# A change to a kernel

A Trainium2 kernel in Tile for eight cores. Each change is traced through the code before it is run; then its result is given, and at the end why.

## The inputs

From the reference program:

~~~python
D_MODEL = 1024
BATCH = 1
SEQ = 512
DEPTH = 1
N_BRANCH = 4
BRANCH_WIDTH = D_MODEL // 4
HEAD_DIM = 64
N_HEADS_SB = BRANCH_WIDTH // HEAD_DIM
N_HEADS_FOX = BRANCH_WIDTH // HEAD_DIM
D_CONV_A = BRANCH_WIDTH
D_SB = N_HEADS_SB * HEAD_DIM
D_FOX = N_HEADS_FOX * HEAD_DIM
D_CONF = BRANCH_WIDTH
CONV_A_WIDTH = 3
CONF_WIDTH = 31
Q_BLOCK = 128
D_IN_PROJ = 3 * D_CONV_A + 3 * D_SB + 3 * D_FOX + N_HEADS_FOX + 2 * D_CONF
N_GROUPS = 4
EXPERTS_PER_GROUP = 8
N_EXPERTS = N_GROUPS * EXPERTS_PER_GROUP
TOP_K_IN_GROUP = 2
D_EXPERT = D_MODEL // 4
EPS = 1e-6
kernel_name = "hybrid_gated_mixers_hmoe"
_drawn_inputs = setup_float32
def setup_float32(seed: int = 0) -> dict:
    key = jax.random.key(0)
    ks = jax.random.split(key, 24)
    f32 = jnp.float32
    def nrm(k, shape, fan_in):
        return jax.random.normal(k, shape, f32) * (fan_in ** -0.5)
    def gain(k, shape):
        return 1.0 + 0.02 * jax.random.normal(k, shape, f32)
    def small(k, shape):
        return 0.02 * jax.random.normal(k, shape, f32)
    return {
        "x": jax.random.normal(ks[0], (BATCH, SEQ, D_MODEL), f32),
        "mix_norm_g": gain(ks[1], (DEPTH, D_MODEL)),
        "w_in": nrm(ks[2], (DEPTH, D_MODEL, D_IN_PROJ), D_MODEL),
        "b_forget": jax.random.uniform(ks[3], (DEPTH, N_HEADS_FOX), f32, 1.0, 5.0),
        "conv_a_w": nrm(ks[4], (DEPTH, CONV_A_WIDTH, D_CONV_A), CONV_A_WIDTH),
        "conf_dw_w": nrm(ks[5], (DEPTH, CONF_WIDTH, D_CONF), CONF_WIDTH),
        "conf_dw_b": small(ks[6], (DEPTH, D_CONF)),
        "conf_ln_g": gain(ks[7], (DEPTH, D_CONF)),
        "conf_ln_b": small(ks[8], (DEPTH, D_CONF)),
        "w_branch": nrm(ks[9], (DEPTH, N_BRANCH, BRANCH_WIDTH, D_MODEL), BRANCH_WIDTH),
        "w_gate": nrm(ks[10], (DEPTH, N_BRANCH, D_MODEL, D_MODEL), D_MODEL),
        "b_gate": small(ks[11], (DEPTH, N_BRANCH, D_MODEL)),
        "w_out": nrm(ks[12], (DEPTH, D_MODEL, D_MODEL), D_MODEL),
        "ffn_norm_g": gain(ks[13], (DEPTH, D_MODEL)),
        "w_router_group": nrm(ks[14], (DEPTH, D_MODEL, N_GROUPS), D_MODEL),
        "w_router_expert": nrm(ks[15], (DEPTH, D_MODEL, N_GROUPS, EXPERTS_PER_GROUP), D_MODEL),
        "w_expert_gate": nrm(ks[16], (DEPTH, N_EXPERTS, D_MODEL, D_EXPERT), D_MODEL),
        "w_expert_up": nrm(ks[17], (DEPTH, N_EXPERTS, D_MODEL, D_EXPERT), D_MODEL),
        "w_expert_down": nrm(ks[18], (DEPTH, N_EXPERTS, D_EXPERT, D_MODEL), D_EXPERT),
        "final_norm_g": gain(ks[19], (D_MODEL,)),
    }
def setup_float32(seed=0):
    import zlib
    import numpy as np
    out = dict(_drawn_inputs(seed))
    spreads = {}
    factors = {'conf_dw_b': 2.875,
     'conf_ln_g': 4.015,
     'conf_ln_b': 11.432,
     'b_gate': 5.959,
     'final_norm_g': 7.978,
     'ffn_norm_g': 3.2}
    for name, (base, spread) in spreads.items():
        noise = np.random.default_rng([zlib.crc32(name.encode()), seed]).standard_normal(out[name].shape)
        drawn = base * np.exp(spread * noise) if base else spread * noise
        out[name] = __import__('jax').numpy.asarray(drawn.astype(out[name].dtype))
    for name, factor in factors.items():
        out[name] = (out[name] * factor).astype(out[name].dtype)
    return out
def setup_inputs():
    return {k: jnp.asarray(v).astype(jnp.bfloat16) for k, v in setup_float32(0).items()}
~~~

## The kernel

This version passes the check below.

~~~python
import numpy as np
import ml_dtypes
import concourse.bass as bass
import concourse.tile as tile
from concourse import mybir
from concourse.kernels.custom_comms.mesh import tile_mesh_allgather_device, tile_mesh_alltoall_device
BF = mybir.dt.bfloat16
F32 = mybir.dt.float32
FH = mybir.dt.float16
I32 = mybir.dt.int32
U16 = mybir.dt.uint16
A = mybir.ActivationFunctionType
OP = mybir.AluOpType
AX = mybir.AxisListType
RG = [list(range(8))]
EPS = 1e-6
NEG = -1.0e30
def input_shard_spec():
    ax = ("core_a", "core_b", "hbm")
    return {
        "w_gate": (None, None, None, ax),
        "b_gate": (None, None, ax),
        "w_branch": (None, None, None, ax),
        "conv_a_w": (None, None, ax),
        "conf_dw_w": (None, None, ax),
        "conf_dw_b": (None, ax),
        "conf_ln_g": (None, ax),
        "conf_ln_b": (None, ax),
        "w_expert_gate": (None, ax, None, None),
        "w_expert_up": (None, ax, None, None),
        "w_expert_down": (None, ax, None, None),
    }
def _tables():
    i = np.arange(128)
    bf = ml_dtypes.bfloat16
    ident = np.eye(128, dtype=np.float32)
    cb = np.concatenate([
        (i[:, None] < i[None, :]).astype(np.float32),
        np.where(i[None, :] > i[:, None], NEG, 0.0),
        (i[:, None] % 32 == np.arange(32)[None, :]).astype(np.float32),
        (i[:, None] < np.arange(64)[None, :]).astype(np.float32),
        np.ones((128, 128), np.float32),
    ], axis=1).astype(bf)
    cf = np.concatenate([
        ident,
        (i[:, None] % 64 == i[None, :] % 64).astype(np.float32),
        i[:, None].astype(np.float32),
        (i[:, None] % 32 == i[None, :] % 32).astype(np.float32),
    ], axis=1).astype(np.float32)
    pcb = np.zeros((8, 128, 576), np.float32)
    pcf = np.zeros((8, 128, 4), np.float32)
    for c in range(8):
        sb = 1.0 if c < 4 else 0.0
        fx = 1.0 - sb
        pcb[c, :, 0:128] = -sb * (i[:, None] >= i[None, :])
        pcb[c, :, 128:256] = -sb
        pcb[c, :, 256:384] = np.where(i[:, None] >= i[None, :], NEG, 0.0) if c < 4 else np.where(i[:, None] > i[None, :], NEG, 0.0)
        pcb[c, :, 384:448] = fx
        pcb[c, :, 448 + 64:576] = sb
        pcf[c, :, 0] = sb
        pcf[c, :, 1] = fx
        pcf[c, :, 2] = -fx
    return ident.astype(bf), cb, cf, pcb.astype(bf), pcf
def kernel(tc, ins, outs):
    nc = tc.nc
    out = outs[0]
    ident_np, cb_np, cf_np, pcb_np, pcf_np = _tables()
    t_ident = nc.inline_tensor(ident_np, name="tab_ident")
    t_cb = nc.inline_tensor(cb_np, name="tab_cb")
    t_cf = nc.inline_tensor(cf_np, name="tab_cf")
    t_pcb = nc.inline_tensor(pcb_np, name="tab_pcb")
    t_pcf = nc.inline_tensor(pcf_np, name="tab_pcf")
    xall_d = nc.dram_tensor("xall_d", [512, 1024], BF)
    eng = mybir.EngineType
    with tc.manual_schedule(engines={eng.PE, eng.Activation, eng.DVE, eng.SP}), tc.tile_pool(name="sb", bufs=1) as sb, tc.tile_pool(name="rot", bufs=6) as rot, tc.psum_pool(name="ps", bufs=1) as ps, \
            tc.psum_pool(name="psr", bufs=4) as psr:
        def mm_tile(dt=F32, shape=(128, 512)):
            return psr.tile(list(shape), dt, tag="mm", name="mm")
        def z_tile(b, dt=F32):
            return ps.tile([128, 512], dt, name=f"z{b}", tag=f"z{b}")
        ALIAS = {"yex": "wgt", "x2Tf": "sp0", "xg0": "xsa", "psend0": "xT", "psend1": "wcat", "recv0": "yall", "recv1": "prt", "oall0": "wo"}
        def S(shape, dt, name):
            return sb.tile(shape, dt, name=name, tag=ALIAS.get(name, name))
        def T(shape, dt, name):
            return rot.tile(shape, dt, name=name, tag="tmp")
        mult, add, sub = OP.mult, OP.add, OP.subtract
        V, G, C, PE = nc.vector, nc.gpsimd, nc.scalar, nc.tensor
        warm = S([128, 512], BF, "warm")
        V.memset(warm[:], 0.0)
        wcat = S([128, 8, 384], BF, "wcat")
        V.memset(wcat[:, :, 129:160], 0.0)
        xsa = S([128, 4, 1024], BF, "xsa")
        for t in range(0, 4, 2):
            nc.sync.dma_start(out=xsa[:, t:t + 2, :], in_=ins["x"][0, t * 128:(t + 2) * 128, :].rearrange("(t p) d -> p t d", p=128))
        xs = [xsa[:, t, :] for t in range(4)]
        ident = S([128, 128], BF, "ident")
        C.dma_start(out=ident[:], in_=t_ident[:])
        gm = S([128, 8], BF, "gm")
        C.dma_start(out=gm[:], in_=ins["mix_norm_g"][0].rearrange("(k p) -> p k", p=128))
        C.preload_act_table_set("natural_log_exp_and_others")
        pid = nc.sync.partition_id()
        w2 = ins["w_in"][0]
        hd = pid % 4
        base = (pid // 4) * 768 + hd * 64 + 768
        def wload(dst, src):
            nc.sync.dma_start(out=dst, in_=src)
        wload(wcat[:, :, 256:288], w2[:, bass.ds(pid * 32 + 2308, 32)].rearrange("(k p) c -> p k c", p=128))
        wload(wcat[:, :, 288:320], w2[:, bass.ds(pid * 32 + 2564, 32)].rearrange("(k p) c -> p k c", p=128))
        wload(wcat[:, :, 320:352], w2[:, bass.ds(pid * 32, 32)].rearrange("(k p) c -> p k c", p=128))
        wload(wcat[:, :, 352:384], w2[:, bass.ds(pid * 32 + 512, 32)].rearrange("(k p) c -> p k c", p=128))
        wload(wcat[:, :, 128:129], w2[:, bass.ds(hd + 2304, 1)].rearrange("(k p) c -> p k c", p=128))
        wload(wcat[:, :, 160:192], w2[:, bass.ds(pid * 32 + 256, 32)].rearrange("(k p) c -> p k c", p=128))
        wload(wcat[:, :, 192:256], w2[:, bass.ds(base + 512, 64)].rearrange("(k p) c -> p k c", p=128))
        wload(wcat[:, :, 0:64], w2[:, bass.ds(base, 64)].rearrange("(k p) c -> p k c", p=128))
        wload(wcat[:, :, 64:128], w2[:, bass.ds(base + 256, 64)].rearrange("(k p) c -> p k c", p=128))
        ph = S([128, 4], F32, "ph")
        G.memset(ph[:], -0.5)
        u4 = S([128, 544], FH, "u4")
        G.memset(u4[:], 0.0)
        dd = S([33, 512], BF, "dd")
        G.memset(dd[:], 0.0)
        bfg = S([1, 1], BF, "bfg")
        nc.sync.dma_start(out=bfg[:], in_=ins["b_forget"][0:1, bass.ds(hd, 1)])
        pcb = S([128, 576], BF, "pcb")
        nc.sync.dma_start(out=pcb[:], in_=t_pcb[bass.ds(pid, 1)].rearrange("a p f -> (a p) f"))
        pcf = S([128, 4], F32, "pcf")
        nc.sync.dma_start(out=pcf[:], in_=t_pcf[bass.ds(pid, 1)].rearrange("a p f -> (a p) f"))
        cdw = S([128, 8], BF, "cdw")
        G.memset(cdw[:], 0.0)
        for j in range(4):
            m = 8 if j < 3 else 7
            G.dma_start(out=cdw[32 * j:32 * j + 32, 0:m], in_=ins["conf_dw_w"][0, j::4, :].rearrange("m c -> c m"))
        cb = S([128, 480], BF, "cb")
        G.dma_start(out=cb[:], in_=t_cb[:])
        cfr = S([1, 96], BF, "cfr")
        for i, nm in enumerate(("conf_dw_b", "conf_ln_g", "conf_ln_b")):
            G.dma_start(out=cfr[:, i * 32:(i + 1) * 32], in_=ins[nm][0:1, :])
        caw = S([128, 3], BF, "caw")
        G.dma_start(out=caw[64:96, :], in_=ins["conv_a_w"][0].rearrange("w c -> c w"))
        cf = S([128, 385], F32, "cf")
        G.dma_start(out=cf[:], in_=t_cf[:])
        bgt = S([128, 4], BF, "bgt")
        G.dma_start(out=bgt[:], in_=ins["b_gate"][0].rearrange("g p -> p g"))
        wgt = S([128, 4, 8, 128], BF, "wgt")
        for g in range(4):
            nc.sync.dma_start(out=wgt[:, g], in_=ins["w_gate"][0, g].rearrange("(k p) f -> p k f", p=128))
        wbr = S([128, 8, 128], BF, "wbr")
        nc.sync.dma_start(out=wbr[64:96, :, :], in_=ins["w_branch"][0, 0].rearrange("(r p) f -> p r f", p=32))
        nc.sync.dma_start(out=wbr[0:64, 0:4, :], in_=ins["w_branch"][0, 1].rearrange("(h p) f -> p h f", p=64))
        nc.sync.dma_start(out=wbr[0:64, 4:8, :], in_=ins["w_branch"][0, 2].rearrange("(h p) f -> p h f", p=64))
        nc.sync.dma_start(out=wbr[96:128, :, :], in_=ins["w_branch"][0, 3].rearrange("(r p) f -> p r f", p=32))
        wo = S([128, 8, 1024], BF, "wo")
        for q in range(4):
            nc.sync.dma_start(out=wo[:, 2 * q:2 * q + 2, :], in_=ins["w_out"][0, 256 * q:256 * q + 256, :].rearrange("(k p) f -> p k f", p=128))
        xo = S([128, 512], BF, "xo")
        for n in range(2):
            nc.sync.dma_start(out=xo[64 * n:64 * n + 64, :], in_=ins["x"][0, bass.ds(pid * 64, 64), n * 512:(n + 1) * 512])
        g2 = S([128, 512], BF, "g2")
        for n in range(2):
            nc.sync.dma_start(out=g2[64 * n:64 * n + 64, :], in_=ins["ffn_norm_g"][0:1, n * 512:(n + 1) * 512].broadcast_to([64, 512]))
        g3 = S([128, 256], BF, "g3")
        for q in range(4):
            nc.sync.dma_start(out=g3[32 * q:32 * q + 32, :], in_=ins["final_norm_g"][q * 256:(q + 1) * 256].unsqueeze(0).broadcast_to([32, 256]))
        wrb = S([128, 8, 36], BF, "wrb")
        for n in range(2):
            nc.sync.dma_start(out=wrb[:, 4 * n:4 * n + 4, 0:4], in_=ins["w_router_group"][0, n * 512:(n + 1) * 512, :].rearrange("(p j) g -> p j g", j=4))
            nc.sync.dma_start(out=wrb[:, 4 * n:4 * n + 4, 4:36], in_=ins["w_router_expert"][0, n * 512:(n + 1) * 512].rearrange("(p j) g e -> p j (g e)", j=4))
        weg = S([128, 4, 8, 256], BF, "weg")
        weu = S([128, 4, 8, 256], BF, "weu")
        wed = S([128, 4, 2, 1024], BF, "wed")
        def load_expert(e):
            nc.sync.dma_start(out=weg[:, e], in_=ins["w_expert_gate"][0, e].rearrange("(k p) f -> p k f", p=128))
            nc.sync.dma_start(out=weu[:, e], in_=ins["w_expert_up"][0, e].rearrange("(k p) f -> p k f", p=128))
            nc.sync.dma_start(out=wed[:, e], in_=ins["w_expert_down"][0, e].rearrange("(k p) f -> p k f", p=128))
        for e in range(3):
            load_expert(e)
        identf = cf[:, 0:128]
        pairm = cf[:, 128:256]
        iop = cf[:, 256:257]
        quadm = cf[:, 257:385]
        msk01 = cb[:, 0:128]
        mqk = cb[:, 128:256]
        oh32 = cb[:, 256:288]
        tri64 = cb[0:64, 288:352]
        onesb = cb[:, 352:480]
        negtri = pcb[:, 0:128]
        negone = pcb[:, 128:256]
        madd = pcb[:, 256:384]
        ones1 = S([1, 512], F32, "ones1")
        G.memset(ones1[:], 1.0)
        acx = S([128, 514], FH, "acx")
        G.memset(acx[64:96, 0:2], 0.0)
        rstm = S([64, 4, 8], F32, "rstm")
        G.memset(rstm[:], 1.0)
        G.memset(rstm[:, :, 0:1], 0.0)
        epst = S([128, 1], F32, "epst")
        V.memset(epst[:], EPS)
        scr = S([128, 1], F32, "scr")
        def table_for(func, after):
            C.activation(scr[0:1, :], after, func)
        def warm_pe(b, n):
            wps = z_tile(b)
            for i in range(n):
                PE.matmul(wps[:], lhsT=warm[:, 0:128], rhs=warm[:], start=True, stop=True)
        tokf = S([128, 512], FH, "tokf")
        G.iota(tokf[:], pattern=[[1, 512]], base=0, channel_multiplier=0, allow_small_or_imprecise_dtypes=True)
        def rsq(dst, src, n):
            G.tensor_tensor(dst, src, ph[:, 0:n], op=OP.pow)
        warm_pe(3, 24)
        ssq = S([128, 4], F32, "ssq")
        lnr = S([128, 4], F32, "lnr")
        rcol = S([128, 4], F32, "rcol")
        dgr = S([128, 4, 128], FH, "dgr")
        gmf = S([128, 8], F32, "gmf")
        xps = [mm_tile() for k in range(4)] + [z_tile(k) for k in range(4)]
        for t in range(4):
            junk = T([128, 1024], BF, f"junk{t}")
            if t % 2 == 0:
                C.activation(junk[:], xs[t], A.Square, accum_out=ssq[:, t:t + 1])
            else:
                V.scalar_tensor_tensor(junk[:], xs[t], 1.0, xs[t], op0=mult, op1=mult, accum_out=ssq[:, t:t + 1])
                t0 = t - 1
                C.activation(lnr[:, t0:t0 + 2], ssq[:, t0:t0 + 2], A.Ln, scale=1.0 / 1024, bias=epst[:])
                C.activation(rcol[:, t0:t0 + 2], lnr[:, t0:t0 + 2], A.Exp, scale=-0.5)
                for tt in (t0, t0 + 1):
                    V.tensor_scalar_mul(dgr[:, tt, :], ident[:], rcol[:, tt:tt + 1])
                    for k in range(8):
                        PE.matmul(xps[k][:, tt * 128:(tt + 1) * 128], lhsT=xs[tt][:, k * 128:(k + 1) * 128], rhs=dgr[:, tt, :], start=True, stop=True)
                if t == 1:
                    V.tensor_copy(gmf[:], gm[:])
        table_for(A.Tanh, rcol[0:1, 3:4])
        ident16 = S([128, 128], FH, "ident16")
        G.tensor_copy(ident16[:], ident[:])
        xT = S([128, 8, 512], FH, "xT")
        for k in range(8):
            if k in (0, 2, 4, 6, 7):
                C.activation(xT[:, k, :], xps[k][:], A.Copy, scale=gmf[:, k:k + 1])
            else:
                V.tensor_scalar_mul(xT[:, k, :], xps[k][:], gmf[:, k:k + 1])
        def proj(c0):
            p = mm_tile()
            for k in range(8):
                PE.matmul(p[:], lhsT=wcat[:, k, c0:c0 + 128], rhs=xT[:, k, :], start=(k == 0), stop=(k == 7))
            return p
        cdwf = S([128, 8], F32, "cdwf")
        G.tensor_scalar_mul(cdwf[:], cdw[:], 0.5)
        dgw = S([128, 8, 32], FH, "dgw")
        G.tensor_mul(dgw[:], cdwf[:].unsqueeze(2).to_broadcast([128, 8, 32]), oh32.unsqueeze(1).to_broadcast([128, 8, 32]))
        dga = S([128, 3, 32], FH, "dga")
        G.tensor_mul(dga[64:96], caw[64:96, :].unsqueeze(2).to_broadcast([32, 3, 32]), oh32[64:96, :].unsqueeze(1).to_broadcast([32, 3, 32]))
        pu = proj(256)
        p2 = proj(128)
        p1 = proj(0)
        tg = T([32, 512], FH, "tg")
        C.activation(tg[:], pu[32:64, :], A.Tanh, scale=0.5)
        table_for(A.Softplus, tg[0:1, 0:1])
        V.scalar_tensor_tensor(u4[0:32, 32:544], tg[:], 1.0, pu[0:32, :], op0=add, op1=mult)
        for j in (1, 2, 3):
            e_ = G if j == 3 else V
            e_.tensor_copy(u4[32 * j:32 * j + 32, 32 - j:544 - j], u4[0:32, 32:544])
        ax = T([128, 512], FH, "ax")
        C.activation(ax[64:96, :], pu[64:96, :], A.Copy)
        V.tensor_mul(acx[64:96, 2:514], pu[96:128, :], ax[64:96, :])
        bfgn = S([1, 1], F32, "bfgn")
        G.tensor_scalar_mul(bfgn[:], bfg[:], -1.0)
        spf = S([1, 512], F32, "spf")
        C.activation(spf[:], p2[0:1, :], A.Softplus, scale=-1.0, bias=bfgn[:])
        vT = S([64, 512], FH, "vT")
        C.activation(vT[:], p2[64:128, :], A.Copy)
        ab = S([128, 512], FH, "ab")
        C.activation(ab[64:96, :], p2[32:64, :], A.Copy)
        drow = S([1, 512], F32, "drow")
        V.tensor_tensor_scan(drow[:], ones1[:], spf[:], 0.0, mult, add)
        qT = S([64, 512], FH, "qT")
        kT = S([64, 512], FH, "kT")
        C.activation(qT[:], p1[0:64, :], A.Copy, scale=0.125)
        V.tensor_copy(kT[:], p1[64:128, :])
        V.tensor_copy(dd[0:1, :], drow[:])
        V.tensor_sub(dd[32:33, :], drow[:], dd[0:1, :])
        cps = mm_tile()
        PE.matmul(cps[:, 128:192], lhsT=onesb[0:1, :], rhs=cfr[:, 32:96], start=True, stop=True)
        for t in range(4):
            for m in range(8):
                PE.matmul(cps[:, t * 32:(t + 1) * 32], lhsT=u4[:, 2 + 4 * m + t * 128:130 + 4 * m + t * 128], rhs=dgw[:, m, :], start=(m == 0), stop=False)
            PE.matmul(cps[:, t * 32:(t + 1) * 32], lhsT=onesb[0:1, :], rhs=cfr[:, 0:32], start=False, stop=True)
        zs, sp = [], []
        for b in range(4):
            z = z_tile(b)
            q0 = b * 128
            w = 512 - q0
            PE.matmul(z[:, 0:w], lhsT=kT[:, q0:q0 + 128], rhs=qT[:, q0:512], start=True, stop=False, skip_group_check=True)
            zs.append(z)
        gb = S([128, 64], F32, "gb")
        ucT = S([128, 4, 32], F32, "ucT")
        usq = S([128, 4, 32], F32, "usq")
        cpv = cps[:, 0:128].rearrange("p (t c) -> p t c", t=4)
        st = S([128, 4, 2], F32, "st")
        C.activation(usq[:], cpv, A.Square)
        V.tensor_reduce(st[:, :, 0:1].rearrange("p t o -> p (t o)"), cpv, axis=AX.X, op=add)
        V.tensor_reduce(st[:, :, 1:2].rearrange("p t o -> p (t o)"), usq[:], axis=AX.X, op=add)
        sta = S([128, 8, 8], F32, "sta")
        tile_mesh_allgather_device(tc, sta[:], st[:].rearrange("p t s -> p (t s)"), "R p f -> S p R f", replica_groups=RG)
        V.tensor_copy(ucT[:], cpv)
        V.tensor_scalar_mul(gb[:], cps[:, 128:192], 0.5)
        for b in range(4):
            w = 512 - b * 128
            s = S([128, 512], FH, f"sp{b}")
            C.activation(s[:, 0:w], zs[b][:, 0:w], A.Softplus)
            G.tensor_mul(s[:, 0:128], s[:, 0:128], msk01)
            sp.append(s)
        table_for(A.Exp, sp[3][0:1, 0:1])
        mcol = S([128, 4], F32, "mcol")
        dgm = S([128, 4, 128], BF, "dgm")
        pm_ = [mm_tile() for b in range(4)]
        for b in range(4):
            w = 128 * (b + 1)
            PE.matmul(pm_[b][:, 0:w], lhsT=qT[:, b * 128:(b + 1) * 128], rhs=kT[:, 0:w], start=True, stop=False, skip_group_check=True)
            PE.matmul(pm_[b][:, b * 128:w], lhsT=ident[:], rhs=mqk, start=False, stop=False, skip_group_check=True)
        for b in range(4):
            w = 128 * (b + 1)
            PE.matmul(pm_[b][:, 0:w], lhsT=onesb[0:33, :], rhs=dd[:, 0:w], start=False, stop=True, skip_group_check=True)
            V.reduce_max(mcol[:, b:b + 1], pm_[b][:, 0:w], axis=AX.X)
            V.tensor_scalar(dgm[:, b, :], ident[:], mcol[:, b:b + 1], pcf[:, 2:3], op0=mult, op1=mult)
        dps = mm_tile()
        for b in range(4):
            PE.matmul(dps[:, b:b + 1], lhsT=drow[:, b * 128:(b + 1) * 128], rhs=pcf[0:1, 1:2], start=True, stop=True)
        dcol = S([128, 4], F32, "dcol")
        V.tensor_copy(dcol[:], dps[:, 0:4])
        vaug = S([128, 4, 65], FH, "vaug")
        G.tensor_copy(vaug[:, :, 64:65].rearrange("p b o -> p (b o)"), pcf[:, 1:2].to_broadcast([128, 4]))
        vps = mm_tile(FH)
        for b in range(4):
            PE.transpose(vps[:, b * 64:(b + 1) * 64], vT[:, b * 128:(b + 1) * 128], ident16[0:64, 0:64])
        V.tensor_copy(vaug[:, :, 0:64], vps[:, 0:256].rearrange("p (b c) -> p b c", b=4))
        for b in range(4):
            z = zs[b]
            w = 512 - b * 128
            PE.matmul(z[:, 0:128], lhsT=ident[:], rhs=madd, start=False, stop=False, skip_group_check=True)
            for b2 in range(b + 1, 4):
                w2_ = 512 - b2 * 128
                PE.matmul(z[:, w - w2_:w], lhsT=negone, rhs=sp[b2][:, 0:w2_], start=False, stop=False, skip_group_check=True)
            PE.matmul(z[:, 0:w], lhsT=negtri, rhs=sp[b][:, 0:w], start=False, stop=False, skip_group_check=True)
        wts = []
        for b in range(4):
            z = zs[b]
            w = 512 - b * 128
            for i in range(b, 4):
                PE.matmul(z[:, (i - b) * 128:(i - b + 1) * 128], lhsT=onesb, rhs=dgm[:, i, :], start=False, stop=(i == 3), skip_group_check=True)
            wt = S([128, 512], FH, f"wt{b}")
            C.activation(wt[:, 0:w], z[:, 0:w], A.Exp, bias=dcol[:, b:b + 1])
            wts.append(wt)
        cap = mm_tile()
        for w in range(3):
            PE.matmul(cap[64:96, :], lhsT=dga[64:96, w, :], rhs=acx[64:96, w:w + 512], start=(w == 0), stop=(w == 2), tile_position=(64, 64))
        ysend = S([128, 512], FH, "ysend")
        sts = S([128, 4, 2], F32, "sts")
        V.tensor_reduce(sts[:].rearrange("p t s -> p (t s)"), sta[:].rearrange("p r f -> p f r"), axis=AX.X, op=add)
        nmu = S([128, 4], F32, "nmu")
        V.tensor_scalar_mul(nmu[:], sts[:, :, 0], -1.0 / 256)
        mu2 = S([128, 4], F32, "mu2")
        V.tensor_mul(mu2[:], nmu[:], nmu[:])
        var = S([128, 4], F32, "var")
        V.scalar_tensor_tensor(var[:], sts[:, :, 1], 1.0 / 256, mu2[:], op0=mult, op1=sub)
        V.tensor_scalar(var[:], var[:], 0.0, EPS, op0=OP.max, op1=add)
        rs0 = S([128, 4], F32, "rs0")
        rsq(rs0[:], var[:], 4)
        V.tensor_add(ucT[:], ucT[:], nmu[:].unsqueeze(2).to_broadcast([128, 4, 32]))
        V.tensor_mul(ucT[:], ucT[:], gb[:, 0:32].unsqueeze(1).to_broadcast([128, 4, 32]))
        V.tensor_mul(ysend[64:96, :], cap[64:96, :], ab[64:96, :])
        V.tensor_mul(ucT[:], ucT[:], rs0[:].unsqueeze(2).to_broadcast([128, 4, 32]))
        V.tensor_add(ucT[:], ucT[:], gb[:, 32:64].unsqueeze(1).to_broadcast([128, 4, 32]))
        sl = S([128, 4, 32], F32, "sl")
        C.activation(sl[:], ucT[:], A.Tanh)
        bgh = S([128, 4], F32, "bgh")
        G.tensor_scalar_mul(bgh[:], bgt[:], 0.5)
        th = []
        def gate(g, p):
            for k in range(8):
                PE.matmul(p[:], lhsT=wgt[:, g, k, :], rhs=xT[:, k, :], start=(k == 0), stop=(k == 7))
            thg = S([128, 512], FH, f"th{g}")
            C.activation(thg[:], p[:], A.Tanh, scale=0.5, bias=bgh[:, g:g + 1])
            th.append(thg)
        yq = mm_tile()
        yqv = yq[:].rearrange("p (b c) -> p b c", b=4)
        for i in range(4):
            for b in range(i + 1):
                PE.matmul(yqv[:, i, 0:65], lhsT=wts[b][:, (i - b) * 128:(i - b + 1) * 128], rhs=vaug[:, b, :], start=(b == 0), stop=(b == i))
        rq = S([128, 4], F32, "rq")
        V.tensor_scalar_add(rq[:], yqv[:, :, 64], pcf[:, 0:1])
        V.reciprocal(rq[:], rq[:])
        yh = S([128, 4, 64], FH, "yh")
        V.tensor_mul(yh[:], yqv[:, :, 0:64], rq[:].unsqueeze(2).to_broadcast([128, 4, 64]))
        yc = S([128, 4, 32], FH, "yc")
        V.scalar_tensor_tensor(yc[:], sl[:], 1.0, ucT[:], op0=add, op1=mult)
        gate(0, z_tile(0))
        yt = mm_tile(FH)
        for i in range(4):
            PE.transpose(yt[0:64, i * 128:(i + 1) * 128], yh[:, i, :], ident16[:])
        V.tensor_copy(ysend[0:64, :], yt[0:64, :])
        ytc = mm_tile()
        for t in range(4):
            PE.matmul(ytc[96:128, t * 128:(t + 1) * 128], lhsT=yc[:, t, :], rhs=ident16[:], start=True, stop=True, tile_position=(0, 96))
        V.tensor_copy(ysend[96:128, :], ytc[96:128, :])
        yall = S([128, 8, 512], FH, "yall")
        tile_mesh_allgather_device(tc, yall[:], ysend[:], "R p f -> S p R f", replica_groups=RG)
        for g in range(1, 4):
            gate(g, z_tile(g))
        pb_ = [z_tile(0), mm_tile(), mm_tile(), mm_tile()]
        for i in range(8):
            PE.matmul(pb_[0][:], lhsT=wbr[64:96, i, :], rhs=yall[64:96, i, :], start=(i == 0), stop=(i == 7), tile_position=(64, 0))
            PE.matmul(pb_[3][:], lhsT=wbr[96:128, i, :], rhs=yall[96:128, i, :], start=(i == 0), stop=(i == 7), tile_position=(96, 0))
        for i in range(8):
            PE.matmul(pb_[1 + i // 4][:], lhsT=wbr[0:64, i, :], rhs=yall[0:64, i, :], start=(i % 4 == 0), stop=(i % 4 == 3), tile_position=(0, 0))
        prt = S([128, 4, 512], FH, "prt")
        for g in (0, 3, 1, 2):
            V.scalar_tensor_tensor(prt[:, g, :], th[g][:], 1.0, pb_[g][:], op0=add, op1=mult)
        V.tensor_add(prt[:, 0, :], prt[:, 0, :], prt[:, 3, :])
        V.tensor_add(prt[:, 1, :], prt[:, 1, :], prt[:, 2, :])
        hT = S([128, 8, 64], FH, "hT")
        V.tensor_add(hT[:].rearrange("p s t -> p (s t)"), prt[:, 0, :], prt[:, 1, :])
        hall = S([128, 8, 64], FH, "hall")
        tile_mesh_alltoall_device(tc, hall[:], hT[:], replica_groups=RG)
        po = mm_tile()
        for r in range(8):
            for n in range(2):
                PE.matmul(po[64 * n:64 * n + 64, :], lhsT=hall[:, r, :], rhs=wo[:, r, n * 512:(n + 1) * 512], start=(r == 0), stop=(r == 7), tile_position=(0, 64 * n), skip_group_check=True)
        x2 = S([128, 512], F32, "x2")
        V.scalar_tensor_tensor(x2[:], po[:], 0.5, xo[:], op0=mult, op1=add)
        xr = S([128, 2, 256], F32, "xr")
        for h in range(2):
            for q in range(4):
                nc.sync.dma_start(out=xr[32 * q:32 * q + 32, h, :], in_=x2[64 * (q // 2) + 32 * h:64 * (q // 2) + 32 * h + 32, (q % 2) * 256:(q % 2) * 256 + 256])
        for tl in (weg, weu, wed):
            V.tensor_copy(tl[0:1, 3, 0, 0:1], x2[0:1, 0:1])
        load_expert(3)
        def rms_scale(src, nm, mat, w):
            jk = T([128, w], F32, "jk" + nm)
            sq = S([128, 1], F32, "sq" + nm)
            C.activation(jk[:], src[:], A.Square, accum_out=sq[:])
            pp = mm_tile()
            PE.matmul(pp[:, 0:1], lhsT=mat, rhs=sq[:], start=True, stop=True)
            ms_ = S([128, 1], F32, "ms" + nm)
            V.tensor_scalar(ms_[:], pp[:, 0:1], 1.0 / 1024, EPS, op0=mult, op1=add)
            rr_ = S([128, 1], F32, "rr" + nm)
            rsq(rr_[:], ms_[:], 1)
            return rr_
        x2g = S([128, 512], F32, "x2g")
        V.tensor_mul(x2g[:], x2[:], g2[:])
        r2 = rms_scale(x2, "a", pairm, 512)
        tps = mm_tile()
        x2gv = x2g[:].rearrange("q (p j) -> q j p", j=4)
        for j in range(4):
            PE.transpose(tps[:, j * 128:(j + 1) * 128], x2gv[:, j, :], identf)
        xn2 = S([128, 512], BF, "xn2")
        V.tensor_scalar_mul(xn2[:], x2g[:], r2[:])
        x2Tf = S([128, 4, 2, 64], F32, "x2Tf")
        C.copy(x2Tf[:].rearrange("p j n t -> p (j n t)"), tps[:])
        tile_mesh_allgather_device(tc, xall_d[:].rearrange("(r t) (n f) -> n t r f", r=8, n=2), xn2[:], "R (n t) f -> S n t R f", sizes={"n": 2}, replica_groups=RG)
        wrf = S([128, 8, 36], F32, "wrf")
        G.tensor_copy(wrf[:], wrb[:])
        pr = mm_tile()
        for n in range(2):
            for j in range(4):
                k = 4 * n + j
                PE.matmul(pr[0:64, 0:36], lhsT=x2Tf[:, j, n, :], rhs=wrf[:, k, :], start=(k == 0), stop=(k == 7))
        lg = S([64, 36], F32, "lg")
        V.tensor_scalar_mul(lg[:], pr[0:64, 0:36], r2[0:64, :])
        gx = S([64, 1], F32, "gx")
        V.reduce_max(gx[:], lg[:, 0:4], axis=AX.X)
        ngx = S([64, 1], F32, "ngx")
        V.tensor_scalar_mul(ngx[:], gx[:], -1.0)
        eg4 = S([64, 4], F32, "eg4")
        sg = S([64, 1], F32, "sg")
        C.activation(eg4[:], lg[:, 0:4], A.Exp, bias=ngx[:], accum_out=sg[:])
        off = S([64, 4], F32, "off")
        V.tensor_scalar(off[:], lg[:, 0:4], gx[:], 1.0, op0=OP.is_ge, op1=sub)
        me = S([64, 32], F32, "me")
        V.scalar_tensor_tensor(me[:].rearrange("p (g e) -> p g e", g=4), off[:].unsqueeze(2).to_broadcast([64, 4, 8]), 1.0e30, lg[:, 4:36].rearrange("p (g e) -> p g e", g=4), op0=mult, op1=add)
        m8 = S([64, 8], F32, "m8")
        V.max(m8[:], me[:])
        mk = S([64, 32], BF, "mk")
        V.tensor_scalar(mk[:], me[:], m8[:, 1:2], 0.0, op0=OP.is_ge, op1=add)
        pp2 = mm_tile()
        PE.matmul(pp2[0:64, 0:32], lhsT=tri64, rhs=mk[:], start=True, stop=True)
        PE.matmul(pp2[0:64, 32:64], lhsT=onesb[0:64, 0:64], rhs=mk[:], start=True, stop=True)
        nl1 = S([64, 1], F32, "nl1")
        V.tensor_scalar_mul(nl1[:], m8[:, 0:1], -1.0)
        we = S([64, 32], F32, "we")
        C.activation(we[:], me[:], A.Exp, bias=nl1[:])
        pl = S([64, 8, 3, 4], F32, "pl")
        pm = S([64, 32], F32, "pm")
        V.scalar_tensor_tensor(pm[:], pp2[0:64, 0:32], 1000.0, mk[:], op0=add, op1=mult)
        V.scalar_tensor_tensor(pl[:, :, 1, :], pm[:].rearrange("p (s e) -> p s e", s=8), -1000.0, pp2[0:64, 32:64].rearrange("p (s e) -> p s e", s=8), op0=add, op1=sub)
        V.tensor_copy(pl[:, :, 2, :], pp2[0:64, 32:64].rearrange("p (s e) -> p s e", s=8))
        cu = S([64, 32], F32, "cu")
        den = S([64, 1], F32, "den")
        V.scalar_tensor_tensor(cu[:], me[:], m8[:, 1:2], we[:], op0=OP.is_ge, op1=mult, accum_out=den[:])
        V.tensor_mul(den[:], den[:], sg[:])
        V.reciprocal(den[:], den[:])
        V.tensor_scalar_mul(pl[:, :, 0, :], cu[:].rearrange("p (s e) -> p s e", s=8), den[:])
        rc = S([64, 8, 3, 4], F32, "rc")
        tile_mesh_alltoall_device(tc, rc[:].rearrange("p r a e -> p r (a e)"), pl[:].rearrange("p r a e -> p r (a e)"), replica_groups=RG)
        pf = S([64, 4, 8], F32, "pf")
        cnt = S([64, 4, 8], F32, "cnt")
        V.tensor_copy(cnt[:], rc[:, :, 2, :].rearrange("p r e -> p e r"))
        V.tensor_tensor_scan(pf[:].rearrange("p e r -> p (e r)"), rstm[:].rearrange("p e r -> p (e r)"), cnt[:].rearrange("p e r -> p (e r)"), 0.0, mult, add)
        pq = S([64, 8, 2, 4], FH, "pq")
        V.tensor_add(pq[:, :, 0, :], rc[:, :, 1, :], pf[:].rearrange("p e r -> p r e"))
        V.tensor_copy(pq[:, :, 1, :], rc[:, :, 0, :])
        idc = S([128, 4], F32, "idc")
        idx = S([128, 4], I32, "idx")
        sw = S([128, 4, 512], BF, "sw")
        pbs, xgs = [], []
        for e in range(4):
            pb = z_tile(e)
            for r in range(8):
                PE.matmul(pb[:, r * 64:(r + 1) * 64], lhsT=pq[:, r, 0, e:e + 1].to_broadcast([64, 128]), rhs=ident16[0:64, 0:64], start=True, stop=True)
            jk5 = T([128, 512], F32, "jk5")
            V.scalar_tensor_tensor(jk5[:], pb[:], iop, tokf[:], op0=OP.is_equal, op1=mult, accum_out=idc[:, e:e + 1])
            V.tensor_copy(idx[:, e:e + 1], idc[:, e:e + 1])
            pbs.append(pb)
            xg = S([128, 1024], BF, f"xg{e}")
            G.indirect_dma_start(xg[:], None, xall_d[:], bass.IndirectOffsetOnAxis(idx[:, e:e + 1], 0))
            xgs.append(xg)
        cbc = S([128, 4, 512], BF, "cbc")
        for e in range(4):
            pc = mm_tile()
            for r in range(8):
                PE.matmul(pc[:, r * 64:(r + 1) * 64], lhsT=pq[:, r, 1, e:e + 1].to_broadcast([64, 128]), rhs=ident16[0:64, 0:64], start=True, stop=True)
            C.copy(cbc[:, e, :], pc[:])
            V.scalar_tensor_tensor(sw[:, e, :], pbs[e][:], iop, cbc[:, e, :], op0=OP.is_equal, op1=mult)
        table_for(A.Silu, cbc[0:1, 3, 0:1])
        yex = S([128, 4, 1024], BF, "yex")
        def stage_x(e):
            xtp = mm_tile(BF, (128, 1024))
            xgT = S([128, 8, 128], BF, f"xgT{e}")
            for k in range(8):
                PE.transpose(xtp[:, k * 128:(k + 1) * 128], xgs[e][:, k * 128:(k + 1) * 128], ident[:])
            V.tensor_copy(xgT[:, 0:4].rearrange("p k s -> p (k s)"), xtp[:, 0:512])
            C.copy(xgT[:, 4:8].rearrange("p k s -> p (k s)"), xtp[:, 512:1024])
            return xgT
        def stage_in(e, xgT):
            pgu = mm_tile()
            for m in range(4):
                wsrc = weg if m < 2 else weu
                c0 = (m % 2) * 128
                for k in range(8):
                    PE.matmul(pgu[:, m * 128:(m + 1) * 128], lhsT=wsrc[:, e, k, c0:c0 + 128], rhs=xgT[:, k, :], start=(k == 0), stop=(k == 7))
            sgl = T([128, 256], F32, "sgl")
            C.activation(sgl[:], pgu[:, 0:256], A.Silu)
            hid = S([128, 2, 128], BF, f"hid{e}")
            V.tensor_mul(hid[:].rearrange("p m s -> p (m s)"), pgu[:, 256:512], sgl[:])
            return hid
        def stage_out(e, hid):
            for n in range(2):
                py = mm_tile()
                for m in range(2):
                    PE.matmul(py[:], lhsT=hid[:, m, :], rhs=wed[:, e, m, n * 512:(n + 1) * 512], start=(m == 0), stop=(m == 1))
                if n == 0:
                    C.copy(yex[:, e, 0:512], py[:])
                else:
                    V.tensor_copy(yex[:, e, 512:1024], py[:])
        xt = [stage_x(0), stage_x(1)]
        hids = [stage_in(0, xt[0])]
        for e in range(1, 4):
            if e + 1 < 4:
                xt.append(stage_x(e + 1))
            hids.append(stage_in(e, xt[e]))
            stage_out(e - 1, hids[e - 1])
        stage_out(3, hids[3])
        recvs = []
        for h in range(2):
            psend = S([128, 8, 256], BF, f"psend{h}")
            for s2 in range(4):
                pcm = mm_tile() if s2 % 2 else z_tile(s2 + h)
                for si in range(2):
                    s = 2 * s2 + si
                    for e in range(4):
                        for q in range(4):
                            PE.matmul(pcm[32 * q:32 * q + 32, si * 256:si * 256 + 256], lhsT=sw[:, e, s * 64 + 32 * h:s * 64 + 32 * h + 32], rhs=yex[:, e, q * 256:(q + 1) * 256], start=(e == 0), stop=(e == 3), tile_position=(0, 32 * q), skip_group_check=True)
                dst = psend[:, 2 * s2:2 * s2 + 2, :].rearrange("p s f -> p (s f)")
                if s2 % 2 == 0:
                    C.copy(dst, pcm[:])
                else:
                    V.tensor_copy(dst, pcm[:])
            recv = S([128, 8, 256], BF, f"recv{h}")
            tile_mesh_alltoall_device(tc, recv[:], psend[:], replica_groups=RG)
            recvs.append(recv)
        for h in range(2):
            pf2 = mm_tile()
            for r in range(8):
                PE.matmul(pf2[:, 0:256], lhsT=ident[:], rhs=recvs[h][:, r, :], start=(r == 0), stop=(r == 7))
            fin = S([128, 256], F32, f"fin{h}")
            V.tensor_add(fin[:], pf2[:, 0:256], xr[:, h, :])
            r3 = rms_scale(fin, f"b{h}", quadm, 256)
            of = S([128, 256], BF, f"of{h}")
            V.scalar_tensor_tensor(of[:], fin[:], r3[:], g3[:], op0=mult, op1=mult)
            oall = S([128, 8, 256], BF, f"oall{h}")
            tile_mesh_allgather_device(tc, oall[:], of[:], "R p f -> S p R f", replica_groups=RG)
            ov = out[0].rearrange("(r h t) (q f) -> h q t r f", r=8, h=2, q=4)
            for q in range(4):
                nc.sync.dma_start(out=ov[h, q], in_=oall[32 * q:32 * q + 32])
~~~

## The check

Each version is built for the chip and then run in the instruction-level simulator with its race detector on. The run must end, and the outputs must be finite and agree with the reference within bounds. A version can fail by a data race, a semaphore race, a deadlock, NaN or inf, wrong values, a read of memory that it has not written, or a refusal by the build. The simulator fills memory that was never written with NaN and refuses most reads of bytes that still belong to an earlier tile. Tile gives a tile its slot at its first write; tiles of one tag take their slots in the order in which the code first writes them, while other ready work may be reordered; a deadlock over slots is found when the kernel is built.

## Change 1, to the kernel above

~~~diff
--- before.py
+++ after.py
@@ -150,30 +150,22 @@
         nc.sync.dma_start(out=wbr[0:64, 4:8, :], in_=ins["w_branch"][0, 2].rearrange("(h p) f -> p h f", p=64))
         nc.sync.dma_start(out=wbr[96:128, :, :], in_=ins["w_branch"][0, 3].rearrange("(r p) f -> p r f", p=32))
         wo = S([128, 8, 1024], BF, "wo")
-        for q in range(4):
-            nc.sync.dma_start(out=wo[:, 2 * q:2 * q + 2, :], in_=ins["w_out"][0, 256 * q:256 * q + 256, :].rearrange("(k p) f -> p k f", p=128))
         xo = S([128, 512], BF, "xo")
         for n in range(2):
             nc.sync.dma_start(out=xo[64 * n:64 * n + 64, :], in_=ins["x"][0, bass.ds(pid * 64, 64), n * 512:(n + 1) * 512])
-        g2 = S([128, 512], BF, "g2")
-        for n in range(2):
-            nc.sync.dma_start(out=g2[64 * n:64 * n + 64, :], in_=ins["ffn_norm_g"][0:1, n * 512:(n + 1) * 512].broadcast_to([64, 512]))
-        g3 = S([128, 256], BF, "g3")
-        for q in range(4):
-            nc.sync.dma_start(out=g3[32 * q:32 * q + 32, :], in_=ins["final_norm_g"][q * 256:(q + 1) * 256].unsqueeze(0).broadcast_to([32, 256]))
-        wrb = S([128, 8, 36], BF, "wrb")
-        for n in range(2):
-            nc.sync.dma_start(out=wrb[:, 4 * n:4 * n + 4, 0:4], in_=ins["w_router_group"][0, n * 512:(n + 1) * 512, :].rearrange("(p j) g -> p j g", j=4))
-            nc.sync.dma_start(out=wrb[:, 4 * n:4 * n + 4, 4:36], in_=ins["w_router_expert"][0, n * 512:(n + 1) * 512].rearrange("(p j) g e -> p j (g e)", j=4))
         weg = S([128, 4, 8, 256], BF, "weg")
         weu = S([128, 4, 8, 256], BF, "weu")
         wed = S([128, 4, 2, 1024], BF, "wed")
-        def load_expert(e):
+        def poke(dst, src):
+            V.tensor_copy(dst, src)
+        def load_wo():
+            for q in range(4):
+                nc.sync.dma_start(out=wo[:, 2 * q:2 * q + 2, :], in_=ins["w_out"][0, 256 * q:256 * q + 256, :].rearrange("(k p) f -> p k f", p=128))
+        def load_gu(e):
             nc.sync.dma_start(out=weg[:, e], in_=ins["w_expert_gate"][0, e].rearrange("(k p) f -> p k f", p=128))
             nc.sync.dma_start(out=weu[:, e], in_=ins["w_expert_up"][0, e].rearrange("(k p) f -> p k f", p=128))
+        def load_dn(e):
             nc.sync.dma_start(out=wed[:, e], in_=ins["w_expert_down"][0, e].rearrange("(k p) f -> p k f", p=128))
-        for e in range(3):
-            load_expert(e)
         identf = cf[:, 0:128]
         pairm = cf[:, 128:256]
         iop = cf[:, 256:257]
@@ -222,12 +214,12 @@
                 t0 = t - 1
                 C.activation(lnr[:, t0:t0 + 2], ssq[:, t0:t0 + 2], A.Ln, scale=1.0 / 1024, bias=epst[:])
                 C.activation(rcol[:, t0:t0 + 2], lnr[:, t0:t0 + 2], A.Exp, scale=-0.5)
-                for tt in (t0, t0 + 1):
-                    V.tensor_scalar_mul(dgr[:, tt, :], ident[:], rcol[:, tt:tt + 1])
-                    for k in range(8):
-                        PE.matmul(xps[k][:, tt * 128:(tt + 1) * 128], lhsT=xs[tt][:, k * 128:(k + 1) * 128], rhs=dgr[:, tt, :], start=True, stop=True)
                 if t == 1:
                     V.tensor_copy(gmf[:], gm[:])
+        for tt in range(4):
+            V.tensor_scalar_mul(dgr[:, tt, :], ident[:], rcol[:, tt:tt + 1])
+            for k in range(8):
+                PE.matmul(xps[k][:, tt * 128:(tt + 1) * 128], lhsT=xs[tt][:, k * 128:(k + 1) * 128], rhs=dgr[:, tt, :], start=True, stop=True)
         table_for(A.Tanh, rcol[0:1, 3:4])
         ident16 = S([128, 128], FH, "ident16")
         G.tensor_copy(ident16[:], ident[:])
@@ -277,6 +269,19 @@
         V.tensor_copy(kT[:], p1[64:128, :])
         V.tensor_copy(dd[0:1, :], drow[:])
         V.tensor_sub(dd[32:33, :], drow[:], dd[0:1, :])
+        g2 = S([128, 512], BF, "g2")
+        for n in range(2):
+            G.dma_start(out=g2[64 * n:64 * n + 64, :], in_=ins["ffn_norm_g"][0:1, n * 512:(n + 1) * 512].broadcast_to([64, 512]))
+        g3 = S([128, 256], BF, "g3")
+        for q in range(4):
+            G.dma_start(out=g3[32 * q:32 * q + 32, :], in_=ins["final_norm_g"][q * 256:(q + 1) * 256].unsqueeze(0).broadcast_to([32, 256]))
+        g2c = S([128, 8], BF, "g2c")
+        for n in range(2):
+            G.dma_start(out=g2c[:, 4 * n:4 * n + 4], in_=ins["ffn_norm_g"][0, n * 512:(n + 1) * 512].rearrange("(p j) -> p j", j=4))
+        wrb = S([128, 8, 36], BF, "wrb")
+        for n in range(2):
+            G.dma_start(out=wrb[:, 4 * n:4 * n + 4, 0:4], in_=ins["w_router_group"][0, n * 512:(n + 1) * 512, :].rearrange("(p j) g -> p j g", j=4))
+            G.dma_start(out=wrb[:, 4 * n:4 * n + 4, 4:36], in_=ins["w_router_expert"][0, n * 512:(n + 1) * 512].rearrange("(p j) g e -> p j (g e)", j=4))
         cps = mm_tile()
         PE.matmul(cps[:, 128:192], lhsT=onesb[0:1, :], rhs=cfr[:, 32:96], start=True, stop=True)
         for t in range(4):
@@ -300,6 +305,8 @@
         V.tensor_reduce(st[:, :, 1:2].rearrange("p t o -> p (t o)"), usq[:], axis=AX.X, op=add)
         sta = S([128, 8, 8], F32, "sta")
         tile_mesh_allgather_device(tc, sta[:], st[:].rearrange("p t s -> p (t s)"), "R p f -> S p R f", replica_groups=RG)
+        poke(wo[0:1, 0, 0:1], st[0:1, 0, 0:1])
+        load_wo()
         V.tensor_copy(ucT[:], cpv)
         V.tensor_scalar_mul(gb[:], cps[:, 128:192], 0.5)
         for b in range(4):
@@ -311,16 +318,23 @@
         table_for(A.Exp, sp[3][0:1, 0:1])
         mcol = S([128, 4], F32, "mcol")
         dgm = S([128, 4, 128], BF, "dgm")
-        pm_ = [mm_tile() for b in range(4)]
+        pma, pmb, pmc = mm_tile(), mm_tile(), mm_tile()
+        pm_ = [pma[:, 0:128], pma[:, 128:384], pmb[:, 0:384], pmc[:]]
         for b in range(4):
             w = 128 * (b + 1)
             PE.matmul(pm_[b][:, 0:w], lhsT=qT[:, b * 128:(b + 1) * 128], rhs=kT[:, 0:w], start=True, stop=False, skip_group_check=True)
             PE.matmul(pm_[b][:, b * 128:w], lhsT=ident[:], rhs=mqk, start=False, stop=False, skip_group_check=True)
-        for b in range(4):
-            w = 128 * (b + 1)
             PE.matmul(pm_[b][:, 0:w], lhsT=onesb[0:33, :], rhs=dd[:, 0:w], start=False, stop=True, skip_group_check=True)
             V.reduce_max(mcol[:, b:b + 1], pm_[b][:, 0:w], axis=AX.X)
             V.tensor_scalar(dgm[:, b, :], ident[:], mcol[:, b:b + 1], pcf[:, 2:3], op0=mult, op1=mult)
+        for b in range(4):
+            z = zs[b]
+            w = 512 - b * 128
+            PE.matmul(z[:, 0:128], lhsT=ident[:], rhs=madd, start=False, stop=False, skip_group_check=True)
+            for b2 in range(b + 1, 4):
+                w2_ = 512 - b2 * 128
+                PE.matmul(z[:, w - w2_:w], lhsT=negone, rhs=sp[b2][:, 0:w2_], start=False, stop=False, skip_group_check=True)
+            PE.matmul(z[:, 0:w], lhsT=negtri, rhs=sp[b][:, 0:w], start=False, stop=False, skip_group_check=True)
         dps = mm_tile()
         for b in range(4):
             PE.matmul(dps[:, b:b + 1], lhsT=drow[:, b * 128:(b + 1) * 128], rhs=pcf[0:1, 1:2], start=True, stop=True)
@@ -332,14 +346,6 @@
         for b in range(4):
             PE.transpose(vps[:, b * 64:(b + 1) * 64], vT[:, b * 128:(b + 1) * 128], ident16[0:64, 0:64])
         V.tensor_copy(vaug[:, :, 0:64], vps[:, 0:256].rearrange("p (b c) -> p b c", b=4))
-        for b in range(4):
-            z = zs[b]
-            w = 512 - b * 128
-            PE.matmul(z[:, 0:128], lhsT=ident[:], rhs=madd, start=False, stop=False, skip_group_check=True)
-            for b2 in range(b + 1, 4):
-                w2_ = 512 - b2 * 128
-                PE.matmul(z[:, w - w2_:w], lhsT=negone, rhs=sp[b2][:, 0:w2_], start=False, stop=False, skip_group_check=True)
-            PE.matmul(z[:, 0:w], lhsT=negtri, rhs=sp[b][:, 0:w], start=False, stop=False, skip_group_check=True)
         wts = []
         for b in range(4):
             z = zs[b]
@@ -380,6 +386,7 @@
             thg = S([128, 512], FH, f"th{g}")
             C.activation(thg[:], p[:], A.Tanh, scale=0.5, bias=bgh[:, g:g + 1])
             th.append(thg)
+        gate(0, mm_tile())
         yq = mm_tile()
         yqv = yq[:].rearrange("p (b c) -> p b c", b=4)
         for i in range(4):
@@ -392,7 +399,6 @@
         V.tensor_mul(yh[:], yqv[:, :, 0:64], rq[:].unsqueeze(2).to_broadcast([128, 4, 64]))
         yc = S([128, 4, 32], FH, "yc")
         V.scalar_tensor_tensor(yc[:], sl[:], 1.0, ucT[:], op0=add, op1=mult)
-        gate(0, z_tile(0))
         yt = mm_tile(FH)
         for i in range(4):
             PE.transpose(yt[0:64, i * 128:(i + 1) * 128], yh[:, i, :], ident16[:])
@@ -403,6 +409,9 @@
         V.tensor_copy(ysend[96:128, :], ytc[96:128, :])
         yall = S([128, 8, 512], FH, "yall")
         tile_mesh_allgather_device(tc, yall[:], ysend[:], "R p f -> S p R f", replica_groups=RG)
+        poke(weg[0:1, 0, 0, 0:1], ysend[96:97, 0:1])
+        load_gu(0)
+        load_dn(0)
         for g in range(1, 4):
             gate(g, z_tile(g))
         pb_ = [z_tile(0), mm_tile(), mm_tile(), mm_tile()]
@@ -418,6 +427,10 @@
         V.tensor_add(prt[:, 1, :], prt[:, 1, :], prt[:, 2, :])
         hT = S([128, 8, 64], FH, "hT")
         V.tensor_add(hT[:].rearrange("p s t -> p (s t)"), prt[:, 0, :], prt[:, 1, :])
+        poke(weg[0:1, 1, 0, 0:1], hT[0:1, 0, 0:1])
+        load_gu(1)
+        load_dn(1)
+        warm_pe(1, 8)
         hall = S([128, 8, 64], FH, "hall")
         tile_mesh_alltoall_device(tc, hall[:], hT[:], replica_groups=RG)
         po = mm_tile()
@@ -430,9 +443,6 @@
         for h in range(2):
             for q in range(4):
                 nc.sync.dma_start(out=xr[32 * q:32 * q + 32, h, :], in_=x2[64 * (q // 2) + 32 * h:64 * (q // 2) + 32 * h + 32, (q % 2) * 256:(q % 2) * 256 + 256])
-        for tl in (weg, weu, wed):
-            V.tensor_copy(tl[0:1, 3, 0, 0:1], x2[0:1, 0:1])
-        load_expert(3)
         def rms_scale(src, nm, mat, w):
             jk = T([128, w], F32, "jk" + nm)
             sq = S([128, 1], F32, "sq" + nm)
@@ -444,20 +454,18 @@
             rr_ = S([128, 1], F32, "rr" + nm)
             rsq(rr_[:], ms_[:], 1)
             return rr_
-        x2g = S([128, 512], F32, "x2g")
-        V.tensor_mul(x2g[:], x2[:], g2[:])
         r2 = rms_scale(x2, "a", pairm, 512)
         tps = mm_tile()
-        x2gv = x2g[:].rearrange("q (p j) -> q j p", j=4)
+        x2v = x2[:].rearrange("q (p j) -> q j p", j=4)
         for j in range(4):
-            PE.transpose(tps[:, j * 128:(j + 1) * 128], x2gv[:, j, :], identf)
+            PE.transpose(tps[:, j * 128:(j + 1) * 128], x2v[:, j, :], identf)
         xn2 = S([128, 512], BF, "xn2")
-        V.tensor_scalar_mul(xn2[:], x2g[:], r2[:])
+        V.scalar_tensor_tensor(xn2[:], x2[:], r2[:], g2[:], op0=mult, op1=mult)
         x2Tf = S([128, 4, 2, 64], F32, "x2Tf")
         C.copy(x2Tf[:].rearrange("p j n t -> p (j n t)"), tps[:])
         tile_mesh_allgather_device(tc, xall_d[:].rearrange("(r t) (n f) -> n t r f", r=8, n=2), xn2[:], "R (n t) f -> S n t R f", sizes={"n": 2}, replica_groups=RG)
         wrf = S([128, 8, 36], F32, "wrf")
-        G.tensor_copy(wrf[:], wrb[:])
+        G.tensor_mul(wrf[:], wrb[:], g2c[:].unsqueeze(2).to_broadcast([128, 8, 36]))
         pr = mm_tile()
         for n in range(2):
             for j in range(4):
@@ -498,6 +506,8 @@
         V.tensor_mul(den[:], den[:], sg[:])
         V.reciprocal(den[:], den[:])
         V.tensor_scalar_mul(pl[:, :, 0, :], cu[:].rearrange("p (s e) -> p s e", s=8), den[:])
+        poke(weg[0:1, 2, 0, 0:1], pl[0:1, 0, 0, 0:1])
+        load_gu(2)
         rc = S([64, 8, 3, 4], F32, "rc")
         tile_mesh_alltoall_device(tc, rc[:].rearrange("p r a e -> p r (a e)"), pl[:].rearrange("p r a e -> p r (a e)"), replica_groups=RG)
         pf = S([64, 4, 8], F32, "pf")
@@ -522,6 +532,10 @@
             xg = S([128, 1024], BF, f"xg{e}")
             G.indirect_dma_start(xg[:], None, xall_d[:], bass.IndirectOffsetOnAxis(idx[:, e:e + 1], 0))
             xgs.append(xg)
+        poke(wed[0:1, 2, 0, 0:1], idc[0:1, 3:4])
+        load_dn(2)
+        load_gu(3)
+        load_dn(3)
         cbc = S([128, 4, 512], BF, "cbc")
         for e in range(4):
             pc = mm_tile()
~~~

### Trace

1. The diff in order.
   - The loads of `wo`, `g2`, `g3`, `wrb` and the experts leave the early SP stretch. `poke`, `load_wo`, `load_gu` and `load_dn` are defined.
   - The `dgr`/`xps` matmuls move out of the `t` loop into `for tt in range(4)`.
   - `g2`, `g3`, `wrb` load on G after `dd`. A new `g2c` [128, 8] bf16 holds 16 bytes a partition.
   - `wo` gets a poke from `st`, then `load_wo()`.
   - `pm_` goes from four "mm" banks to three: `pma` holds b=0 and b=1. Its two loops merge.
   - The `z` accumulation block moves ahead of `dps`.
   - `gate(0, ...)` moves ahead of `yq`, from z0 to an "mm" slot.
   - Pokes and loads for experts 0 and 1 are added, with `warm_pe(1, 8)` on bank z1.
   - `x2g` is removed. The transposes read `x2`, `xn2` becomes a fused op, and `wrf` takes the gain.
   - Pokes and loads for experts 2 and 3 are added.

2. `xps` hunk. For t=1 the code fills `rcol[:, 0:2]`, for t=3 `rcol[:, 2:4]`; only then do tt=0..3 run. tt=0 writes columns 0:128 of all eight banks, tt=3 columns 384:512. Every matmul has `start=True, stop=True`, so a cleared bit never meets an accumulating matmul. V does the `gmf` copy at t=1, before `xT` reads it. z3 was last written by `warm_pe(3, 24)` on the same engine, and `junk0..3` use four of six "tmp" slots. The hunk changes order only.

3. Who writes `g2`, `g3`, `wrb`, `g2c` before use? Each is a full-tile set of G DMAs: `g2` partitions 0:64 and 64:128, `g3` four blocks of 32, `wrb` columns 0:4 and 4:36 for both n, `g2c` columns 0:4 and 4:8. First readers (`xn2`, `wrf`, `of`) come later in the code under the same names, so Tile makes them wait. Source and destination dtypes are bf16, and the Trainium skill's DMA page lets GpSimd issue plain copies. `wrb` needs 512 short runs per DMA, 32 per engine, far from a descriptor limit.

4. `poke(wo[0:1, 0, 0:1], st[0:1, 0, 0:1])`: could it destroy a weight? It writes one bf16 element, and `load_wo` q=0 then covers `wo[:, 0:2, :]`, so the write-after-write dependence puts the DMA after the poke. q=0..3 cover rows 0..7. The "wo" tag is next taken by `oall0`, whose first write follows the `po` matmuls. On SP the load waits for `st`, which needs only local PE, ACT and V work earlier in the code. No wait runs backward.

5. `pm_` shares a bank: does b=1 ruin b=0? For b=0, `pma[:, 0:128]` receives q·k with start, the mask, then `dd` with stop. For b=1, the `start=True` matmul targets `pma[:, 128:384]`, 256 columns, and clears the bank's written bits but not its data. b=0 has no matmul left, and its data stays for `reduce_max`. The b=1 mask goes to columns 128:256 of the view, that is 256:384 of the bank, inside the range just started. b=2 uses 384 columns of `pmb`, b=3 all 512 of `pmc`.

6. The same bank is then read by V (b=0 `reduce_max`) and written by PE (b=1). Is that a bank collision? Both accesses are on the one tile `pma`, and Tile serializes same-bank accesses of two engines within a tensor. PE for b=1 therefore waits for V's b=0 read, which is queued behind the `wo` poke, `ucT` and `gb`; none needs a later PE instruction. The wait ends.

7. The "mm" slots, four in all, in first-write order: `pu, p2, p1, cps, pma, pmb, pmc, dps, vps, cap, gate0, yq, yt, ytc, pb1, pb2, pb3`.
   - `pma`, `pmb`, `pmc` take those of `pu`, `p2`, `p1`, whose readers (`acx`, `ab`, `kT` and others) stand earlier.
   - `dps` needs `cps` freed by `gb`, or `pma` after b=1; both are ahead on V.
   - `vps` and `cap` follow `reduce_max` reads, and `gate0` can take `pmc` after b=3. `yq` needs `dps`, freed by `dcol`.
   - `yt` and `ytc` need `vps` (freed by the `vaug` copy) and `cap` (freed by the `ysend[64:96]` multiply). That multiply follows the `sta` gather on V, and the gather's send needs `st`.
   - `pb1..3` need `gate0` (ACT tanh after `sl`), `yq` (V `yh`) and `yt` (V copy), all earlier.
   
   No first write waits on a later instruction of its own queue.

8. The moved `z` block: is an input late or a group broken? It reads `sp[b]` after softplus and the `msk01` multiply, both earlier, and `negone`, `negtri`, `madd`. Each `z` was started over its full width w and still has bits set, as nothing else starts in z0..z3 meanwhile. For b=0, b2=3, columns 384:512 are written, as before. `dgm` terms still come afterwards with the stop at i=3, so the sum has the same terms.

9. `gate(0, mm_tile())`: `th` still gets index 0 first, and `xT`, `wgt`, `bgh` are written earlier. z0 goes from `zs[0]`, last read by the `wt0` exp, to `pb_[0]`. `warm_pe(1, 8)` reuses z1 after the `th1` activation reads it; its result is unread and the next z1 tile starts with `start=True`. `warm` has its own tag.

10. Expert pokes. `poke(weg[0:1, 0, 0, 0:1], ysend[96:97, 0:1])` has one input and starts at partitions 96 and 0, both legal quadrant starts; the element was written by the `ytc` copy. The others read `hT`, `pl` and `idc[0:1, 3:4]`, each just written in full or by the e=3 `accum_out`. Each poked element lies in the slice then loaded: `weg[:, 0]`, `weg[:, 1]`, `weg[:, 2]`, `wed[:, 2]`. Counting loads, gate/up for 0, 1, 2, 3 and down for 0, 1, 2, 3 each occur once, all before `stage_in` and `stage_out`. A poke beside an in-flight load of another expert touches different bytes.

11. Router values. `tps[p, j*128 + 64n + t]` holds `x2[64n+t, 4p+j]`, feature n·512+4p+j. `wrb[p, 4n+j]` holds the router row of that feature, and `g2c[p, 4n+j]` the gain of it. So `wrf` times `x2Tf` sums x2·g2·w as before. The product of two bf16 values fits fp32 exactly, so only fp32 rounding placement moves. A near tie in top-2 could in principle flip, but nothing printed suggests one. `xn2` = (x2·r2)·g2 differs from (x2·g2)·r2 only by fp32 rounding before the bf16 write; its operands are SBUF and start at partition 0. `wrf` on G reads only SBUF, with a stride-0 broadcast like `dgw`.

12. Space falls: `x2g` frees 2 KiB a partition and `g2c` adds 32 bytes. PSUM keeps four z banks plus four rotating ones.

13. Weighing: no fault was found on any schedule. The riskiest new access is the b=1 `start=True` into `pma` beside the finished b=0 scores. It is closed by the merged loop, which issues the `dd` matmul with `stop=True` and the `reduce_max` for b=0 before b=1 begins on that tile. The remaining doubt is the unprinted engine use of the collectives and the rounding in routing. The forecast is a pass.

Verdict before the run: it passes the check (chance of passing: 87 in 100).

### Result

The version passed the check.

## Why change 1 passed

A near version produced NaN or inf:

~~~text
concourse.bass_interp.WorkerFailure: Worker process crashed during simulation: 5 (exit code 1), 8 (exit code 1)
Worker 5 raised bass_rust.NonfiniteError: rq_564 has 704 nonfinite elements, 2.1484375%
(The other workers' errors are in this exception's `raised`, and on stderr.)
~~~

From that version to this one:

~~~diff
--- before.py
+++ after.py
@@ -325,6 +325,4 @@
             PE.matmul(pm_[b][:, 0:w], lhsT=qT[:, b * 128:(b + 1) * 128], rhs=kT[:, 0:w], start=True, stop=False, skip_group_check=True)
             PE.matmul(pm_[b][:, b * 128:w], lhsT=ident[:], rhs=mqk, start=False, stop=False, skip_group_check=True)
-        for b in range(4):
-            w = 128 * (b + 1)
             PE.matmul(pm_[b][:, 0:w], lhsT=onesb[0:33, :], rhs=dd[:, 0:w], start=False, stop=True, skip_group_check=True)
             V.reduce_max(mcol[:, b:b + 1], pm_[b][:, 0:w], axis=AX.X)
~~~

The risky place is `pma`, which holds `pm_[0]` in columns 0:128 and `pm_[1]` in 128:384 of one bank. The PSUM skill page decides it: a `start=True` matmul clears the written bits, not the data, over the whole 2 KiB bank on the quadrants written, and a later matmul without start overwrites where a bit is clear.

In the near version b=1 starts before the `dd` matmul of b=0. That matmul, `start=False`, then replaces the masked q·k scores in columns 0:128 instead of adding. `mcol[:, 0:1]` becomes roughly the largest cumulative decay of the block, unmasked, too high for early rows. Likely their fp16 exponentials in `wts` then reach 0, so the denominator is 0 on a forget-gate core and `V.reciprocal(rq[:], rq[:])` gives inf. The message names `rq_564`; 704 of 32768 elements fits the 64-fold broadcast read of `rq`, hence 11 entries. It does not name the bank.

Removing the second loop header makes b=0 run start, mask, `dd` with `stop=True`, and `reduce_max` before b=1 starts. b=1 then clears bits of a finished group and leaves its data. In the kernel before, four separate banks protected the split loops. A chip run of the near version is not run; by the page's rule it would get the same wrong sums without an error.

The trace in hindsight. Step 5 decided it: "b=0 has no matmul left", so the clear by b=1 costs nothing; step 13 names the same line. The near run confirms that this order matters.

Step 7 is false in one place: its first-write order ends "`pb1, pb2, pb3`". The loop writes `pb_[3]` beside `pb_[0]` first, so the order is `pb_[3]`, `pb_[1]`, `pb_[2]`. The three slots needed are unchanged.

Step 4 is also too narrow where it says that `st` "needs only local PE, ACT and V work". The `cps` matmuls behind `st` read `dgw` and the j=3 rows of `u4`, which G computes, and `cb` and `cfr`, which G loads. That work is local and earlier in the code, so the step's conclusion stands.

The send in step 7 rests on collective code that is not printed. The pass settles, for these inputs, the doubts of step 13 about the collectives and routing ties.

To carry over. When two accumulation groups that share a quadrant are packed into one PSUM bank, check that every matmul of the first is issued before the second's `start=True`, since that clears the bits of the whole bank on the quadrants it writes.
